# A change to a kernel

A Trainium2 kernel in Tile. Each change is traced through the code before it is run; then its result is given, and at the end why.

## The inputs

From the reference program:

~~~python
D_MODEL = 1024
BATCH = 1
SEQ = 256
DEPTH = 2
DEC_BATCH = 1
DEC_SEQ = 256
PAST_LEN = 128
GRID_W = 64
N_EVEN = (DEPTH + 1) // 2
N_ODD = DEPTH // 2
NA_HEADS = 8
NA_HEAD_DIM = 64
NA_WIDTH = NA_HEADS * NA_HEAD_DIM
NA_WIN_R = 8
NA_WIN_C = 16
SGU_WIDTH = 512
SGU_GROUPS = 4
SGU_GROUP_DIM = SGU_WIDTH // SGU_GROUPS
SGU_CHUNK = 128
MLA_HEADS = 8
MLA_Q_LORA = 256
MLA_KV_LORA = 128
MLA_NOPE = 64
MLA_ROPE = 32
MLA_V = 64
MLA_WIDTH = MLA_HEADS * MLA_V
MLA_Q_BLOCK = 128
ROPE_THETA = 10000.0
CONV_WIDTH = 512
CONV_K = 31
D_FF = 2816
FFN_CONV_K = 3
LN_EPS = 1e-5
RMS_EPS = 1e-6
ALPHA = (2 * DEPTH) ** 0.25
BETA = (8 * DEPTH) ** -0.25
EVEN_IN = 3 * NA_WIDTH + 2 * SGU_WIDTH
EVEN_MIX = NA_WIDTH + SGU_WIDTH
ODD_IN = MLA_Q_LORA + MLA_KV_LORA + MLA_ROPE + 2 * CONV_WIDTH
ODD_MIX = MLA_WIDTH + CONV_WIDTH
kernel_name = 'hybrid_natten_sgu_mla_conformer_encoder'
~~~

The reference program's inputs, by name, type and shape:

~~~text
x_prompt: float32 [1, 256, 1024]
x_sample: float32 [1, 256, 1024]
w_in_even: float32 [1, 1024, 2560]
rpb: float32 [1, 8, 15, 31]
sgu_ln_g: float32 [1, 512]
sgu_ln_b: float32 [1, 512]
sgu_w: float32 [1, 4, 128, 128]
sgu_b: float32 [1, 4, 128]
w_out_even: float32 [1, 1024, 1024]
w_in_odd: float32 [1, 1024, 1440]
q_norm_g: float32 [1, 256]
w_uq: float32 [1, 256, 768]
kv_norm_g: float32 [1, 128]
w_ukv: float32 [1, 128, 1024]
conv_w: float32 [1, 31, 512]
conv_b: float32 [1, 512]
conv_ln_g: float32 [1, 512]
conv_ln_b: float32 [1, 512]
w_out_odd: float32 [1, 1024, 1024]
ffn_w_up: float32 [2, 1024, 5632]
ffn_conv_w: float32 [2, 3, 5632]
ffn_conv_b: float32 [2, 5632]
ffn_w_down: float32 [2, 2816, 1024]
ln1_g: float32 [2, 1024]
ln1_b: float32 [2, 1024]
ln2_g: float32 [2, 1024]
ln2_b: float32 [2, 1024]
~~~

## The kernel

This version passes the check below. Parts that the changes do not touch are left out, as marked.

~~~python
from contextlib import ExitStack
import concourse.bass as bass
import concourse.tile as tile
from concourse import mybir
from concourse.masks import make_identity
# ... lines 6 to 11 stand in the diff
P = 128
D = 1024
KC = 8
S = 256
T = 512
NT = 4
ALPHA = 4.0 ** 0.25
# ... lines 19 to 24 stand in the diff
                  ("fw0", 44 * 4), ("fw1", 44 * 4), ("qg", 2), ("kvg", 1),
                  ("cw", 4 * 32), ("clg", 4), ("clb", 4)):
    PCOL[_name] = (_n, _w)
    _n += _w
NPAR = _n
class Ctx:
    pass
def bcast_rows(ap, offset, n):
    return bass.AP(ap.tensor, offset, [[0, P], [1, n]])
@with_exitstack
def tile_encoder(ctx: ExitStack, tc: tile.TileContext, I, O):
    nc = tc.nc
    const = ctx.enter_context(tc.tile_pool(name="const", bufs=1))
    rawp = ctx.enter_context(tc.tile_pool(name="rawp", bufs=4))
    wp = ctx.enter_context(tc.tile_pool(name="wp", bufs=12))
    actp = ctx.enter_context(tc.tile_pool(name="actp", bufs=30))
# ... lines 41 to 47 stand in the diff
        return f"{s}_{cnt[0]}"
    def act(shape, dt=F32, s="a"):
        return actp.tile(shape, dt, tag="act", name=nm(s))
    def tmp(shape, dt=F32, s="t"):
# ... lines 52 to 61 stand in the diff
        hi = wp.tile([P, 1024], F32R, tag="w", name=nm("whi"))
        nc.scalar.copy(out=hi[:, :n], in_=raw[:, :n])
        lo = wp.tile([P, 1024], F32R, tag="w", name=nm("wlo"))
        nc.vector.tensor_tensor(out=lo[:, :n], in0=raw[:, :n], in1=hi[:, :n].bitcast(F32), op=ALU.subtract)
        return hi, lo
    def split(dst, src, sl=slice(0, 512)):
        nc.scalar.copy(out=dst[:, 0, sl], in_=src)
        nc.vector.tensor_tensor(out=dst[:, 1, sl], in0=src, in1=dst[:, 0, sl].bitcast(F32), op=ALU.subtract)
    ident = const.tile([P, P], F32, name="ident")
    make_identity(nc, ident)
    par = const.tile([P, NPAR], F32, name="par")
    nc.scalar.dma_start(out=par, in_=I["par"])
    epsc = const.tile([P, 3], F32, name="epsc")
    nc.vector.memset(epsc[:, 0:1], LN_EPS)
    nc.vector.memset(epsc[:, 1:2], RMS_EPS)
    nc.vector.memset(epsc[:, 2:3], -0.5)
    def pc(name, i):
        o, _ = PCOL[name]
        return par[:, o + i:o + i + 1]
    def gemm_feat(ps, hi, lo, xT, seqs=(0, 1), n=KC):
        if len(seqs) == 2:
            tsl = slice(0, T)
        else:
            tsl = slice(seqs[0] * S, seqs[0] * S + S)
        for k in range(n):
            xh, xl = xT[k][:, 0, tsl], xT[k][:, 1, tsl]
            wh, wl = hi[:, k * P:(k + 1) * P], lo[:, k * P:(k + 1) * P]
            mm(ps[:, tsl], wh, xh, k == 0, False)
            mm(ps[:, tsl], wh, xl, False, False)
            mm(ps[:, tsl], wl, xh, False, k == n - 1)
    def gemm_tok(pss, xk, t, hi, lo, slices, first, last):
        xh, xl = xk[:, 0, t * P:(t + 1) * P], xk[:, 1, t * P:(t + 1) * P]
        for ps, sl in zip(pss, slices):
            n = sl.stop - sl.start
            mm(ps[:, :n], xh, hi[:, sl], first, False)
            mm(ps[:, :n], xh, lo[:, sl], False, False)
        for ps, sl in zip(pss, slices):
            n = sl.stop - sl.start
            mm(ps[:, :n], xl, hi[:, sl], False, last)
    def rstd_of(var, eps):
        r = small(2, "rstd")
        nc.vector.tensor_scalar(out=r[:, 0:1], in0=var, scalar1=eps, scalar2=None, op0=ALU.add)
        nc.gpsimd.tensor_tensor(out=r[:, 1:2], in0=r[:, 0:1], in1=epsc[:, 2:3], op=ALU.pow)
        return r[:, 1:2]
    def stats(srcs):
        st = sp.tile([P, 2, 6], F32, tag="st", bufs=4, name=nm("st"))
        for i, s_ in enumerate(srcs):
            nc.vector.bn_stats(out=st[:, i, :], in_=s_)
        mv = small(2, "mv")
        nc.vector.bn_aggr(out=mv, in_=st[:, :len(srcs), :])
        return mv[:, 0:1], rstd_of(mv[:, 1:2], LN_EPS)
    def normalize(out, src, mu, rstd):
        nc.vector.tensor_scalar(out=out, in0=src, scalar1=mu, scalar2=rstd, op0=ALU.subtract, op1=ALU.mult)
    xscr = [nc.dram_tensor(f"xscr{i}", (NT, P, D), F32, kind="Internal").ap() for i in range(3)]
# ... lines 116 to 146 stand in the diff
        banks = {}
        for t in range(NT):
# ... lines 149 to 155 stand in the diff
            if q == 1:
                sl = slice(s * S, s * S + S)
                for k in range(KC):
                    if s == 0:
                        xT.append(act([P, 2, T], F32R, "xT"))
                    src = banks[k // 2][:, (k % 2) * S:(k % 2) * S + S]
# ... lines 162 to 214 stand in the diff
            x = act([P, 2, T], F32R, "xT")
            split(x, xr[:, :T])
            xT.append(x)
            hi, lo = wload(I["wug"][k], 1024)
            for c in range(4):
                sl = slice(c * P, (c + 1) * P)
                mm(psu[c], hi[:, sl], x[:, 0, :], k == 0, False)
                mm(psu[c], hi[:, sl], x[:, 1, :], False, False)
                mm(psu[c], lo[:, sl], x[:, 0, :], False, k == KC - 1)
            for t in range(NT):
                gemm_tok([psg[t]], x, t, hi, lo, [slice(512, 1024)], k == 0, k == KC - 1)
        sgr = act([P, 1024], s="sgr")
        nc.gpsimd.dma_start(out=sgr, in_=bcast_rows(I["sgu_rows"], 0, 1024))
        sgb = act([P, 1024], s="sgb")
        nc.gpsimd.dma_start(out=sgb[:, :512], in_=bcast_rows(I["sgu_rows"], 1024, 512))
        nc.gpsimd.dma_start(out=sgb[:, 512:], in_=I["sgu_wT"])
        uT, vt = [], []
        for i in range(2):
            uT.append(act([P, 2, 512], s="uT"))
            vt.append(act([P, 2, 512], s="vt"))
        for c in range(4):
            nc.scalar.activation(out=uT[c // 2][:, c % 2, :], in_=psu[c], func=AF.Gelu_apprx_tanh)
        for t in range(NT):
            v = vt[t // 2][:, t % 2, :]
            nc.scalar.activation(out=v, in_=psg[t], func=AF.Gelu_apprx_tanh)
            mu, rstd = stats([v])
# ... lines 241 to 246 stand in the diff
            for kk in range(2):
                k = 2 * k2 + kk
                for t in range(NT):
                    gemm_tok([psv[t]], xT[k], t, hi, lo, [slice(kk * 512, kk * 512 + 512)], k == 0, k == KC - 1)
# ... lines 251 to 269 stand in the diff
                hi, lo = wload(I["wqk"][:, 2 * p + j].rearrange("p k n -> p (k n)"), 1024)
# ... lines 271 to 357 stand in the diff
            for kk in range(2):
# ... lines 359 to 364 stand in the diff
            a = tmp([P, nh, 32], s="ra")
            b = tmp([P, nh, 32], s="rb")
            nc.vector.tensor_tensor(out=a, in0=src, in1=rope[:, q, 0:1, :].broadcast_to([P, nh, 32]), op=ALU.mult)
            nc.vector.tensor_tensor(out=b[:, :, 0:16], in0=src[:, :, 16:32],
                                    in1=rope[:, q, 1:2, 0:16].broadcast_to([P, nh, 16]), op=ALU.mult)
            nc.vector.tensor_tensor(out=b[:, :, 16:32], in0=src[:, :, 0:16],
# ... lines 371 to 378 stand in the diff
                ss = small(1, "ss")
                nc.scalar.activation(out=c[:, o:o + w], in_=psc[t][:, o:o + w], func=AF.Square, accum_out=ss)
                v = small(1, "v")
                nc.vector.tensor_scalar(out=v, in0=ss, scalar1=1.0 / w, scalar2=None, op0=ALU.mult)
                rstd = rstd_of(v, RMS_EPS)
                nc.vector.tensor_scalar(out=c[:, o:o + w], in0=psc[t][:, o:o + w], scalar1=rstd, scalar2=None,
                                        op0=ALU.mult)
            apply_rope(c[:, None, 384:416], psc[t][:, None, 384:416], t % 2, 1)
            for i in range(3):
                nc.tensor.transpose(ct_ps[i][:, t * P:(t + 1) * P], c[:, i * P:(i + 1) * P], ident)
            nc.tensor.transpose(ct_ps[3][0:32, t * P:(t + 1) * P], c[:, 384:416], ident)
        for i in range(3):
            xv = tmp([P, 512], s="cv")
# ... lines 392 to 468 stand in the diff
        last_up = None
        banks = {}
        order = [[(0, 1)], ] + [[(j,)] for j in range(2, NPAIR)]
        loaded = {}
        def conv(ps, ch):
            c = tmp([P, 2, S], s="cv")
            pv = ps.rearrange("p (s t) -> p s t", s=2)
            nc.scalar.activation(out=c, in_=pv, func=AF.Identity, scale=pc(fw, ch * 4 + 1), bias=pc(fw, ch * 4 + 3))
            nc.vector.scalar_tensor_tensor(out=c[:, :, 1:S], in0=pv[:, :, 0:S - 1], scalar=pc(fw, ch * 4),
                                           in1=c[:, :, 1:S], op0=ALU.mult, op1=ALU.add)
            nc.vector.scalar_tensor_tensor(out=c[:, :, 0:S - 1], in0=pv[:, :, 1:S], scalar=pc(fw, ch * 4 + 2),
                                           in1=c[:, :, 0:S - 1], op0=ALU.mult, op1=ALU.add)
            return c
        def evac(j, psg, psv):
            cg = conv(psg, 2 * j)
            cv = conv(psv, 2 * j + 1)
            nc.scalar.activation(out=cg, in_=cg, func=AF.Silu)
            nc.vector.tensor_tensor(out=cg, in0=cg, in1=cv, op=ALU.mult)
            g = act([P, 2, T], F32R, "gT")
            split(g, cg.rearrange("p s t -> p (s t)"))
            gT.append(g)
        def load(j):
            out = []
            for v in range(2):
                hi, lo = wload(wu[:, j, v].rearrange("p k n -> p (k n)"), 1024)
                out.append((bank(pA, "up"), hi, lo))
            return out
        head = [load(0), load(1)]
        for s in range(2):
            for hd in head:
                for ps, hi, lo in hd:
# ... lines 500 to 512 stand in the diff
                gemm_tok([psB[t]], gT[k], t, *w0[k], halves[1:], k == 0, False)
        psA = [bank(pA, "dn0") for _ in range(NT)]
        for k in range(2):
            for t in range(NT):
                gemm_tok([psA[t]], gT[k], t, *w0[k], halves[:1], k == 0, False)
        NL = 4
        after = None
        for k in range(2, NPAIR - NL):
            w = wload(wd[k], 1024)
# ... lines 522 to 528 stand in the diff
            for i in range(NL):
                gemm_tok([psA[t], psB[t]], gT[NPAIR - NL + i], t, *w[i], halves, False, i == NL - 1)
# ... lines 531 to 549 stand in the diff
        nc.vector.tensor_tensor(out=res.x[t], in0=res.x[t], in1=res.rows[1], op=ALU.add)
        nc.sync.dma_start(out=O["y"][t], in_=res.x[t])
def layout(inp):
    import numpy as np
    f = {k: np.asarray(v) for k, v in inp.items()}
    a = {}
    x = np.concatenate([f["x_prompt"][0], f["x_sample"][0]], axis=0)
    a["x"] = x.reshape(NT, P, D)
    a["xT"] = x.T.reshape(KC, P, T)
    wi = f["w_in_even"][0]
    a["wug"] = wi[:, 1536:2560].reshape(KC, P, 1024)
    a["wv"] = wi[:, 1024:1536].reshape(KC, P, 512).transpose(1, 0, 2)
    a["wqk"] = wi[:, :1024].reshape(KC, P, 2, 4, P).transpose(1, 3, 2, 0, 4).reshape(P, 8, KC, P)
    for i, n in enumerate(("w_out_even", "w_out_odd")):
        a[f"wout{i}"] = f[n][0].reshape(KC, P, 2, 512).transpose(1, 2, 0, 3)
    for l in range(2):
        a[f"wup{l}"] = f["ffn_w_up"][l].reshape(KC, P, 2, NPAIR, P).transpose(1, 3, 2, 0, 4)
        a[f"wdn{l}"] = f["ffn_w_down"][l].reshape(NPAIR, P, D)
    wo = f["w_in_odd"][0]
    a["wglu"] = wo[:, 416:].reshape(KC, P, 2, 4, P).transpose(1, 3, 2, 0, 4)
    a["wc"] = wo[:, :416].reshape(KC, P, 416).transpose(1, 0, 2)
    a["wuq"] = f["w_uq"][0].reshape(2, P, 768).transpose(1, 0, 2)
    a["wukv"] = f["w_ukv"][0].reshape(P, 8, 2, 64).transpose(0, 2, 1, 3).reshape(P, 1024)
    def cols(v):
        return v.reshape(-1, P).T
    par = []
    for n in ("ln1_g0", "ln1_b0", "ln2_g0", "ln2_b0", "ln1_g1", "ln1_b1"):
        par.append(cols(f[n[:-1]][int(n[-1])]))
    for l in range(2):
        w = np.concatenate([f["ffn_conv_w"][l], f["ffn_conv_b"][l][None]], axis=0)
        w = w.reshape(4, 2, NPAIR, P).transpose(3, 2, 1, 0)
        par.append(w.reshape(P, -1))
    par.append(cols(f["q_norm_g"][0]))
    par.append(cols(f["kv_norm_g"][0]))
    w = np.concatenate([f["conv_w"][0], f["conv_b"][0][None]], axis=0)
    par.append(w.reshape(32, 4, P).transpose(2, 1, 0).reshape(P, -1))
    par.append(cols(f["conv_ln_g"][0]))
    par.append(cols(f["conv_ln_b"][0]))
    a["par"] = np.concatenate(par, axis=1)
    a["rows"] = np.stack([f["ln1_g"][0], f["ln1_b"][0], f["ln2_g"][0], f["ln2_b"][0],
                          f["ln1_g"][1], f["ln1_b"][1], f["ln2_g"][1], f["ln2_b"][1]])
    a["sgu_rows"] = np.concatenate([f["sgu_ln_g"][0], f["sgu_ln_b"][0], f["sgu_b"][0].reshape(-1)])[None]
    a["sgu_wT"] = f["sgu_w"][0].transpose(2, 0, 1).reshape(P, 512)
    rp = np.pad(f["rpb"][0][:, 4:11], ((0, 0), (0, 0), (48, 48)), mode="edge")
    win = np.lib.stride_tricks.sliding_window_view(rp, 64, axis=2)
    a["rpb"] = win[:, :, ::-1, :].transpose(2, 0, 1, 3)
    c = np.arange(64)
    c0 = np.clip(c - 8, 0, 48)
    ok = (c[None, :] >= c0[:, None]) & (c[None, :] < c0[:, None] + 16)
    m = np.where(ok, np.float32(0), np.float32(-1e30)).astype(np.float32)
    a["mask"] = np.concatenate([m, m], axis=0)
    pos = np.arange(S, dtype=np.float32)
# ... lines 602 to 604 left out
    r = np.stack([np.concatenate([co, co], 1), np.concatenate([-si, si], 1)], axis=1)
    a["rope"] = r.reshape(2, P, 2, 32).transpose(1, 0, 2, 3).astype(np.float32)
    return {k: np.ascontiguousarray(v) for k, v in a.items()}
def kernel(**inputs):
# ... lines 609 to 613 left out
    I = {k: nc.dram_tensor("in_" + k, v.shape, mybir.dt.from_np(v.dtype), kind="ExternalInput").ap()
         for k, v in arrays.items()}
    O = {"y": nc.dram_tensor("out_y", (NT, P, D), F32, kind="ExternalOutput").ap()}
    with tile.TileContext(nc) as tc:
        tile_encoder(tc, I, O)
    r = run_bass_kernel_spmd(nc, [{"in_" + k: v for k, v in arrays.items()}], core_ids=[0])
    y = np.asarray(r.results[0]["out_y"]).reshape(2, 1, S, D)
    return y[0], y[1]
~~~

## The check

Each version is built for the chip and then run in the instruction-level simulator with its race detector on. The run must end, and the outputs must be finite and agree with the reference within bounds. A version can fail by a data race, a semaphore race, a deadlock, NaN or inf, wrong values, a read of memory that it has not written, or a refusal by the build. The simulator fills memory that was never written with NaN and refuses most reads of bytes that still belong to an earlier tile. Tile gives a tile its slot at its first write; tiles of one tag take their slots in the order in which the code first writes them, while other ready work may be reordered; a deadlock over slots is found when the kernel is built. The race detector takes semaphore waits and drains, with what follows from them, as order. Queue order serves between TensorE's matmuls and transposes, except in the row-tile case below; on another engine it does not order a compute instruction's write after an earlier compute instruction's read, whatever the distance. It also counts as data races, when nothing orders them, two engines on one PSUM bank and 32-partition quadrant, reads included; two matmuls from different row tiles of one tiling mode into one bank and quadrant; and two Pool instructions in which different Q7 cores both read or both write the same 16 partitions, the cores being counted from each operand's start partition. A wait on an engine's compute instruction covers its earlier compute instructions. Most reads of SBUF or PSUM bytes last written under another tensor's name are refused, padding included.

## Change 1, to the kernel above

~~~diff
--- before.py
+++ after.py
@@ -6,6 +6,7 @@
 from concourse._compat import with_exitstack
 F32 = mybir.dt.float32
 F32R = mybir.dt.float32r
+BF16 = mybir.dt.bfloat16
 AF = mybir.ActivationFunctionType
 ALU = mybir.AluOpType
 AX = mybir.AxisListType
@@ -19,6 +20,7 @@
 LN_EPS = 1e-5
 RMS_EPS = 1e-6
 NPAIR = 22
+NPOOL = 12
 PCOL = {}
 _n = 0
 for _name, _w in (("ln1_g0", 8), ("ln1_b0", 8), ("ln2_g0", 8), ("ln2_b0", 8), ("ln1_g1", 8), ("ln1_b1", 8),
@@ -41,7 +43,8 @@
     tp = ctx.enter_context(tc.tile_pool(name="tp", bufs=8))
     sp = ctx.enter_context(tc.tile_pool(name="sp", bufs=24))
     pA = ctx.enter_context(tc.tile_pool(name="pA", bufs=4, space=bass.MemoryType.PSUM))
-    pB = ctx.enter_context(tc.tile_pool(name="pB", bufs=4, space=bass.MemoryType.PSUM))
+    pB = ctx.enter_context(tc.tile_pool(name="pB", bufs=2, space=bass.MemoryType.PSUM))
+    pC = ctx.enter_context(tc.tile_pool(name="pC", bufs=2, space=bass.MemoryType.PSUM))
     cnt = [0]
     def nm(s):
         cnt[0] += 1
@@ -52,10 +55,23 @@
         return tp.tile(shape, dt, tag="tmp", name=nm(s))
     def small(w, s="s"):
         return sp.tile([P, w], F32, tag="small", name=nm(s))
+    class Ring:
+        def __init__(self, n, s):
+            self.t = [act([P, 2, 512], s=s) for _ in range(n)]
+            self.i = 0
+        def get(self):
+            j = self.i % (2 * len(self.t))
+            self.i += 1
+            return self.t[j // 2][:, j % 2, :].rearrange("p (a k) -> p a k", a=2)
     def bank(pool, s="ps"):
         return pool.tile([P, 512], F32, tag="b", name=nm(s))
+    last_mm = [None]
     def mm(out, lhsT, rhs, first, last):
-        nc.tensor.matmul(out=out, lhsT=lhsT, rhs=rhs, start=first, stop=last)
+        last_mm[0] = nc.tensor.matmul(out=out, lhsT=lhsT, rhs=rhs, start=first, stop=last)
+    def after_mm(ins, m):
+        tc.add_manual_dep(ins.ins, m.ins.name,
+                          mybir.DependencyInfo(mybir.DependencyClass.Sync, mybir.DependencyReason.DATA),
+                          reason="paced")
     def wload(src, n):
         raw = rawp.tile([P, 1024], F32, tag="raw", name=nm("raw"))
         nc.sync.dma_start(out=raw[:, :n], in_=src)
@@ -116,31 +132,35 @@
     class Res:
         def __init__(self, src, gi, after):
             self.x = []
+            self.sm = [small(4, "sm") for _ in range(NT)]
             self.rows = act([P, 1024], s="rowg"), act([P, 1024], s="rowb")
-            self.r = [None] * NT
             for t in range(NT):
                 x = act([P, 1024], s="xres")
-                ins = nc.gpsimd.dma_start(out=x, in_=src[t])
-                self.dep(ins, after)
+                after_mm(nc.gpsimd.dma_start(out=x, in_=src[t]), after)
                 self.x.append(x)
             for row, j in zip(self.rows, (0, 1)):
-                ins = nc.gpsimd.dma_start(out=row, in_=bcast_rows(I["rows"], (2 * gi + j) * D, D))
-                self.dep(ins, after)
-        def dep(self, ins, after):
-            if after is not None:
-                tc.add_manual_dep(ins.ins, after.ins.name,
-                                  mybir.DependencyInfo(mybir.DependencyClass.Sync, mybir.DependencyReason.DATA),
-                                  reason="late residual")
+                after_mm(nc.gpsimd.dma_start(out=row, in_=bcast_rows(I["rows"], (2 * gi + j) * D, D)), after)
         def add(self, t, ps, half):
             sl = slice(half * 512, half * 512 + 512)
             nc.vector.scalar_tensor_tensor(out=self.x[t][:, sl], in0=self.x[t][:, sl], scalar=ALPHA, in1=ps,
-                                           op0=ALU.mult, op1=ALU.add)
+                                           op0=ALU.mult, op1=ALU.add, accum_out=self.sm[t][:, half:half + 1])
+        def stat(self, t):
+            sm, x = self.sm[t], self.x[t]
+            nc.vector.tensor_scalar(out=sm[:, 2:3], in0=sm[:, 0:1], scalar1=sm[:, 1:2], scalar2=-1.0 / D,
+                                    op0=ALU.add, op1=ALU.mult)
+            junk = tmp([P, 1024], BF16, s="junk")
+            nc.scalar.activation(out=junk, in_=x, func=AF.Square, bias=sm[:, 2:3], accum_out=sm[:, 3:4])
+            v = small(2, "v")
+            nc.vector.tensor_scalar(out=v[:, 0:1], in0=sm[:, 3:4], scalar1=1.0 / D, scalar2=LN_EPS,
+                                    op0=ALU.mult, op1=ALU.add)
+            nc.gpsimd.tensor_tensor(out=v[:, 1:2], in0=v[:, 0:1], in1=epsc[:, 2:3], op=ALU.pow)
+            return sm[:, 2:3], v[:, 1:2]
         def norm(self, t):
             x = self.x[t]
-            mu, rstd = stats([x[:, 0:512], x[:, 512:1024]])
-            normalize(x, x, mu, rstd)
-        def affine(self, t):
-            nc.gpsimd.tensor_tensor(out=self.x[t], in0=self.x[t], in1=self.rows[0], op=ALU.mult)
+            nmu, rstd = self.stat(t)
+            nc.vector.tensor_scalar(out=x, in0=x, scalar1=nmu, scalar2=rstd, op0=ALU.add, op1=ALU.mult)
+        def affine(self, t, after):
+            after_mm(nc.gpsimd.tensor_tensor(out=self.x[t], in0=self.x[t], in1=self.rows[0], op=ALU.mult), after)
             nc.gpsimd.tensor_tensor(out=self.x[t], in0=self.x[t], in1=self.rows[1], op=ALU.add)
     def ln_to_feat(res, gname, bname, scr):
         xT = []
@@ -149,7 +169,7 @@
             s, q = divmod(t, 2)
             res.norm(t)
             if q == 0:
-                banks = [bank(pB, "lnT") for _ in range(4)]
+                banks = [bank(pB if i < 2 else pC, "lnT") for i in range(4)]
             for k in range(KC):
                 nc.tensor.transpose(banks[k // 2][:, (k % 2) * S + q * P:(k % 2) * S + q * P + P],
                                     res.x[t][:, k * P:(k + 1) * P], ident)
@@ -162,53 +182,49 @@
                     g, b = pc(gname, k), pc(bname, k)
                     xv = tmp([P, S], s="xv")
                     nc.scalar.activation(out=xv, in_=src, func=AF.Identity, scale=g, bias=b)
-                    nc.vector.tensor_copy(out=xT[k][:, 0, sl], in_=xv)
+                    nc.scalar.activation(out=xT[k][:, 0, sl], in_=src, func=AF.Identity, scale=g, bias=b)
                     nc.vector.tensor_tensor(out=xT[k][:, 1, sl], in0=xv, in1=xT[k][:, 0, sl].bitcast(F32),
                                             op=ALU.subtract)
-        for t in range(NT):
-            res.affine(t)
-            nc.gpsimd.dma_start(out=scr[t], in_=res.x[t])
-        return xT
-    def out_proj(wname, mixT, groups, src, gi, after, late=()):
-        res = Res(src, gi, after)
-        W = I[wname]
-        full = [slice(0, 512)]
-        def load(half, g):
+        def spill():
+            for t in range(NT):
+                res.affine(t, last_mm[0])
+                nc.gpsimd.dma_start(out=scr[t], in_=res.x[t])
+        return xT, spill
+    class OutProj:
+        def __init__(self, wname, mixT, g0, g1):
+            self.W, self.mixT, self.g = I[wname], mixT, (g0, g1)
+            self.ps = [None, None]
+        def load(self, half, g):
             out = {}
             for j in range(0, 4, 2):
-                hi, lo = wload(W[:, half, g[j]:g[j] + 2, :].rearrange("p k n -> p (k n)"), 1024)
+                hi, lo = wload(self.W[:, half, g[j]:g[j] + 2, :].rearrange("p k n -> p (k n)"), 1024)
                 for jj in range(2):
                     out[g[j] + jj] = (hi[:, jj * 512:(jj + 1) * 512], lo[:, jj * 512:(jj + 1) * 512])
             return out
-        g0, g1 = groups
-        ps0 = [bank(pA, "op0") for _ in range(NT)]
-        w = load(0, g0)
-        for k in g0:
-            for t in range(NT):
-                gemm_tok([ps0[t]], mixT[k], t, w[k][0], w[k][1], full, k == g0[0], False)
-        for f in late:
-            f()
-        ps1 = [bank(pB, "op1") for _ in range(NT)]
-        w = load(1, g0)
-        for k in g0:
-            for t in range(NT):
-                gemm_tok([ps1[t]], mixT[k], t, w[k][0], w[k][1], full, k == g0[0], False)
-        w = load(0, g1)
-        for k in g1:
-            for t in range(NT):
-                gemm_tok([ps0[t]], mixT[k], t, w[k][0], w[k][1], full, False, k == g1[-1])
-        for t in range(NT):
-            res.add(t, ps0[t], 0)
-        w = load(1, g1)
-        for t in range(NT):
-            for k in g1:
-                gemm_tok([ps1[t]], mixT[k], t, w[k][0], w[k][1], full, False, k == g1[-1])
-            res.add(t, ps1[t], 1)
-        return res
+        def step(self, k, t, half, w):
+            gemm_tok([self.ps[half][t]], self.mixT[k], t, w[k][0], w[k][1], [slice(0, 512)],
+                     k == self.g[0][0], k == self.g[1][-1])
+        def first(self, half):
+            self.ps[half] = [bank(pA, "op0") for _ in range(NT)] if half == 0 else dn_banks()
+            w = self.load(half, self.g[0])
+            for k in self.g[0]:
+                for t in range(NT):
+                    self.step(k, t, half, w)
+        def second(self, src, gi):
+            res = Res(src, gi, last_mm[0])
+            w = [self.load(h, self.g[1]) for h in range(2)]
+            for t in range(NT):
+                for h in range(2):
+                    for k in self.g[1]:
+                        self.step(k, t, h, w[h])
+                    res.add(t, self.ps[h][t], h)
+            return res
+    def dn_banks():
+        return [bank(pB if t < 2 else pC, "dn1") for t in range(NT)]
     def even_mixer():
         xT = []
         psu = [bank(pA, "u") for _ in range(4)]
-        psg = [bank(pB, "g") for _ in range(4)]
+        psg = dn_banks()
         for k in range(KC):
             xr = rawp.tile([P, 1024], F32, tag="raw", name=nm("xraw"))
             nc.sync.dma_start(out=xr[:, :T], in_=I["xT"][k])
@@ -241,6 +257,33 @@
             normalize(v, v, mu, rstd)
             nc.gpsimd.tensor_tensor(out=v, in0=v, in1=sgr[:, 0:512], op=ALU.mult)
             nc.gpsimd.tensor_tensor(out=v, in0=v, in1=sgr[:, 512:1024], op=ALU.add)
+        mask = const.tile([P, 64], F32, name="mask")
+        nc.gpsimd.dma_start(out=mask, in_=I["mask"])
+        mixT = [None] * 8
+        biases = []
+        for p in range(4):
+            bias = act([P, 2, 2, 4, 64], s="bias")
+            for qt in range(2):
+                for rr in range(2):
+                    rq = 2 * qt + rr
+                    nc.gpsimd.dma_start(out=bias[rr * 64:rr * 64 + 64, :, qt].rearrange("p h r c -> p h (r c)"),
+                                        in_=I["rpb"][:, 2 * p:2 * p + 2, 3 - rq:7 - rq, :].rearrange(
+                                            "p h r c -> p h (r c)"))
+            bv = bias.rearrange("p a b c d -> p (a b c) d")
+            nc.gpsimd.tensor_tensor(out=bv, in0=bv, in1=mask[:, None, :].broadcast_to([P, 16, 64]), op=ALU.add)
+            biases.append(bias)
+        def sgu(g):
+            ps = bank(pC, "sg")
+            for n in range(NT):
+                mm(ps[:, n * P:(n + 1) * P], vt[n // 2][:, n % 2, g * P:(g + 1) * P],
+                   sgb[:, 512 + g * P:512 + (g + 1) * P], True, True)
+            m = tmp([P, 512], s="sgm")
+            nc.vector.tensor_tensor(out=m.rearrange("p (n q) -> p n q", n=4),
+                                    in0=ps.rearrange("p (n q) -> p n q", n=4),
+                                    in1=sgb[:, None, g * P:(g + 1) * P].broadcast_to([P, 4, P]), op=ALU.add)
+            nc.vector.tensor_tensor(out=m, in0=m, in1=uT[g // 2][:, g % 2, :], op=ALU.mult)
+            mixT[4 + g] = act([P, 2, T], F32R, "mixT")
+            split(mixT[4 + g], m)
         psv = [bank(pA, "v") for _ in range(NT)]
         for k2 in range(4):
             hi, lo = wload(I["wv"][:, 2 * k2:2 * k2 + 2, :].rearrange("p k n -> p (k n)"), 1024)
@@ -251,19 +294,11 @@
         V = [act([P, 2, 512], s="V") for _ in range(2)]
         for t in range(NT):
             nc.scalar.copy(out=V[t // 2][:, t % 2, :], in_=psv[t])
-        mask = const.tile([P, 64], F32, name="mask")
-        nc.gpsimd.dma_start(out=mask, in_=I["mask"])
-        mixT = [None] * 8
+        for g in range(4):
+            sgu(g)
+        er, PTr = Ring(2, "er"), Ring(2, "PTr")
         for p in range(4):
-            bias = act([P, 2, 2, 4, 64], s="bias")
-            for qt in range(2):
-                for rr in range(2):
-                    rq = 2 * qt + rr
-                    nc.gpsimd.dma_start(out=bias[rr * 64:rr * 64 + 64, :, qt].rearrange("p h r c -> p h (r c)"),
-                                        in_=I["rpb"][:, 2 * p:2 * p + 2, 3 - rq:7 - rq, :].rearrange(
-                                            "p h r c -> p h (r c)"))
-            bv = bias.rearrange("p a b c d -> p (a b c) d")
-            nc.gpsimd.tensor_tensor(out=bv, in0=bv, in1=mask[:, None, :].broadcast_to([P, 16, 64]), op=ALU.add)
+            bias = biases[p]
             qk = act([P, 2, T], s="qk")
             for j in range(2):
                 ps = bank(pA, "qk")
@@ -271,87 +306,96 @@
                 gemm_feat(ps, hi, lo, xT)
                 nc.scalar.copy(out=qk[:, j, :], in_=ps)
             mixT[p] = act([P, 2, T], F32R, "mixT")
-            def post(ps, h, bias=bias):
-                sc = tmp([P, 2, S], s="sc")
+            def post(ps, h, sc, bias=bias):
                 nc.vector.scalar_tensor_tensor(out=sc, in0=ps, scalar=0.125,
                                                in1=bias[:, h].rearrange("p a r c -> p a (r c)"),
                                                op0=ALU.mult, op1=ALU.add)
                 return sc
             attention(p, lambda h: qk[h * 64:(h + 1) * 64, 0, :], lambda h: qk[h * 64:(h + 1) * 64, 1, :],
-                      V, mixT[p], post, 1.0)
-        for g in range(4):
-            ps = bank(pA, "sg")
-            for n in range(NT):
-                mm(ps[:, n * P:(n + 1) * P], vt[n // 2][:, n % 2, g * P:(g + 1) * P],
-                   sgb[:, 512 + g * P:512 + (g + 1) * P], True, True)
-            m = tmp([P, 512], s="sgm")
-            nc.vector.tensor_tensor(out=m.rearrange("p (n q) -> p n q", n=4),
-                                    in0=ps.rearrange("p (n q) -> p n q", n=4),
-                                    in1=sgb[:, None, g * P:(g + 1) * P].broadcast_to([P, 4, P]), op=ALU.add)
-            nc.vector.tensor_tensor(out=m, in0=m, in1=uT[g // 2][:, g % 2, :], op=ALU.mult)
-            mixT[4 + g] = act([P, 2, T], F32R, "mixT")
-            split(mixT[4 + g], m)
-        return out_proj("wout0", mixT, ([4, 5, 6, 7], [0, 1, 2, 3]), I["x"], 0, None)
-    def attention(p, qh, kh, V, mix, post, scale):
+                      V, mixT[p], post, er, PTr)
+        flush_pv()
+        op = OutProj("wout0", mixT, [4, 5, 6, 7], [0, 1, 2, 3])
+        op.first(0)
+        op.first(1)
+        return op.second(I["x"], 0)
+    pend = []
+    def attention(p, qh, kh, V, mix, post, er, PTr):
         for s in range(2):
-            PT = act([P, 2, 2, S], s="PT")
+            PT = [PTr.get(), PTr.get()]
             pss = [bank(pB, "s").rearrange("p (a k) -> p a k", a=2) for _ in range(2)]
             for qt in range(2):
                 for h in range(2):
                     mm(pss[h][:, qt, :], qh(h)[:, s * S + qt * P:s * S + qt * P + P], kh(h)[:, s * S:s * S + S],
                        True, True)
             for h in range(2):
-                sc = post(pss[h], h)
-                mx = small(2, "mx")
-                nc.vector.tensor_reduce(out=mx, in_=sc, axis=AX.X, op=ALU.max)
+                e = er.get()
+                sc = post(pss[h], h, e)
                 nmx = small(2, "nmx")
-                nc.vector.tensor_scalar(out=nmx, in0=mx, scalar1=-scale, scalar2=None, op0=ALU.mult)
+                nc.vector.tensor_reduce(out=nmx, in_=sc, axis=AX.X, op=ALU.max, negate=True)
                 rs = small(2, "rs")
-                e = tmp([P, 2, S], s="e")
                 for qt in range(2):
-                    nc.scalar.activation(out=e[:, qt, :], in_=sc[:, qt, :], func=AF.Exp, scale=scale,
+                    nc.scalar.activation(out=e[:, qt, :], in_=sc[:, qt, :], func=AF.Exp,
                                          bias=nmx[:, qt:qt + 1], accum_out=rs[:, qt:qt + 1])
                 ri = small(2, "ri")
                 nc.vector.reciprocal(out=ri, in_=rs)
                 for qt in range(2):
                     nc.gpsimd.tensor_scalar(out=e[:, qt, :], in0=e[:, qt, :], scalar1=ri[:, qt:qt + 1], scalar2=None,
                                             op0=ALU.mult)
-                pt = bank(pB, "pt")
+                pt = bank(pC, "pt")
                 for kc in range(2):
                     for qt in range(2):
                         nc.tensor.transpose(pt[:, (2 * kc + qt) * P:(2 * kc + qt + 1) * P],
                                             e[:, qt, kc * P:(kc + 1) * P], ident)
-                nc.scalar.copy(out=PT[:, h], in_=pt.rearrange("p (k q) -> p k q", k=2))
-            pv = bank(pB, "pv")
-            for kc in range(2):
-                for h in range(2):
-                    mm(pv[h * 64:(h + 1) * 64, :S], V[s][:, kc, (2 * p + h) * 64:(2 * p + h + 1) * 64], PT[:, h, kc, :],
-                       kc == 0, kc == 1)
-            split(mix, pv[:, :S], slice(s * S, s * S + S))
-    def odd_mixer(xT):
-        CT = 4
-        dpad = []
-        for i in range(CT):
+                nc.scalar.copy(out=PT[h], in_=pt.rearrange("p (k q) -> p k q", k=2))
+            def pv_stage(s=s, PT=PT):
+                pv = bank(pC, "pv")
+                for kc in range(2):
+                    for h in range(2):
+                        mm(pv[h * 64:(h + 1) * 64, :S], V[s][:, kc, (2 * p + h) * 64:(2 * p + h + 1) * 64],
+                           PT[h][:, kc, :], kc == 0, kc == 1)
+                split(mix, pv[:, :S], slice(s * S, s * S + S))
+            flush_pv()
+            pend.append(pv_stage)
+    def flush_pv():
+        while pend:
+            pend.pop()()
+    def odd_mixer(xT, spill):
+        dpad = [None] * 4
+        def glu(idx, by_seq):
             pss = []
-            for j in range(2):
-                ps = bank(pA, "glu")
-                hi, lo = wload(I["wglu"][:, i, j].rearrange("p k n -> p (k n)"), 1024)
-                pss.append((ps, hi, lo))
-            if i < 2:
+            for i in idx:
+                for j in range(2):
+                    hi, lo = wload(I["wglu"][:, i, j].rearrange("p k n -> p (k n)"), 1024)
+                    pss.append((bank(pA, "glu"), hi, lo))
+            if by_seq:
                 for s in range(2):
                     for ps, hi, lo in pss:
                         gemm_feat(ps, hi, lo, xT, (s,))
             else:
                 for ps, hi, lo in pss:
                     gemm_feat(ps, hi, lo, xT)
-            sg = tmp([P, 512], s="sig")
-            nc.scalar.activation(out=sg, in_=pss[1][0], func=AF.Sigmoid)
-            d = act([P, 2, S + 30], s="dpad")
-            nc.gpsimd.memset(d[:, :, 0:15], 0.0)
-            nc.gpsimd.memset(d[:, :, S + 15:S + 30], 0.0)
-            nc.vector.tensor_tensor(out=d[:, :, 15:15 + S], in0=pss[0][0].rearrange("p (s t) -> p s t", s=2),
-                                    in1=sg.rearrange("p (s t) -> p s t", s=2), op=ALU.mult)
-            dpad.append(d)
+            for n, i in enumerate(idx):
+                sg = tmp([P, 512], s="sig")
+                nc.scalar.activation(out=sg, in_=pss[2 * n + 1][0], func=AF.Sigmoid)
+                d = act([P, 2, S + 30], s="dpad")
+                nc.gpsimd.memset(d[:, :, 0:15], 0.0)
+                nc.gpsimd.memset(d[:, :, S + 15:S + 30], 0.0)
+                nc.vector.tensor_tensor(out=d[:, :, 15:15 + S], in0=pss[2 * n][0].rearrange("p (s t) -> p s t", s=2),
+                                        in1=sg.rearrange("p (s t) -> p s t", s=2), op=ALU.mult)
+                dpad[i] = d
+            for i in idx:
+                if i % 2 == 0:
+                    acc.append(act([P, 2, 2, S], s="acc"))
+                    acc2.append(act([P, 2, 2, S], s="acc2"))
+                a, a2 = acc[-1][:, i % 2], acc2[-1][:, i % 2]
+                nc.vector.tensor_scalar(out=a, in0=dpad[i][:, :, 0:S], scalar1=pc("cw", i * 32),
+                                        scalar2=pc("cw", i * 32 + 31), op0=ALU.mult, op1=ALU.add)
+                nc.scalar.activation(out=a2, in_=dpad[i][:, :, 31 - NPOOL:31 - NPOOL + S], func=AF.Copy,
+                                     scale=pc("cw", i * 32 + 31 - NPOOL))
+        acc, acc2 = [], []
+        pr_ring = Ring(1, "pr")
+        glu((0, 1), True)
+        spill()
         psc = [bank(pA, "c") for _ in range(NT)]
         for k2 in range(4):
             hi, lo = wload(I["wc"][:, 2 * k2:2 * k2 + 2, :].rearrange("p k n -> p (k n)"), 832)
@@ -359,6 +403,7 @@
                 k = 2 * k2 + kk
                 for t in range(NT):
                     gemm_tok([psc[t]], xT[k], t, hi, lo, [slice(kk * 416, kk * 416 + 416)], k == 0, k == KC - 1)
+        glu((2,), False)
         rope = const.tile([P, 2, 2, 32], F32, name="rope")
         nc.gpsimd.dma_start(out=rope, in_=I["rope"])
         def apply_rope(out, src, q, nh):
@@ -371,8 +416,8 @@
                                     in1=rope[:, q, 1:2, 16:32].broadcast_to([P, nh, 16]), op=ALU.mult)
             nc.vector.tensor_tensor(out=out, in0=a, in1=b, op=ALU.add)
         cT = [act([P, 2, T], F32R, "cT") for _ in range(3)]
-        krT = act([P, T], s="krT")
-        ct_ps = [bank(pB, "cT") for _ in range(4)]
+        kT = [act([P, 2, T], s="kT") for _ in range(4)]
+        ct_ps = dn_banks()
         for t in range(NT):
             c = tmp([P, 416], s="cn")
             for i, (o, w) in enumerate(((0, 256), (256, 128))):
@@ -392,77 +437,84 @@
             g = pc("qg", i) if i < 2 else pc("kvg", 0)
             nc.scalar.activation(out=xv, in_=ct_ps[i], func=AF.Copy, scale=g)
             split(cT[i], xv)
-        nc.scalar.copy(out=krT[64:96, :], in_=ct_ps[3][0:32, :])
+        for i in range(4):
+            nc.scalar.copy(out=kT[i][64:96, :, :], in_=ct_ps[3][0:32, None, :].broadcast_to([32, 2, T]))
         wq = [wload(I["wuq"][:, k, :], 768) for k in range(2)]
         qT = [act([P, 2, T], s="qT") for _ in range(4)]
-        kT = [act([P, 2, T], s="kT") for _ in range(4)]
-        qtoks = []
         for t in range(NT):
             qtok = act([P, 8, 96], s="qtok")
             for hf in range(2):
-                ps = bank(pA, "q")
+                ps = bank(pB, "q")
                 for k in range(2):
                     gemm_tok([ps], cT[k], t, wq[k][0], wq[k][1], [slice(hf * 384, hf * 384 + 384)], k == 0, k == 1)
                 pv = ps[:, :384].rearrange("p (h d) -> p h d", h=4)
                 nc.scalar.copy(out=qtok[:, hf * 4:hf * 4 + 4, 0:64], in_=pv[:, :, 0:64])
                 apply_rope(qtok[:, hf * 4:hf * 4 + 4, 64:96], pv[:, :, 64:96], t % 2, 4)
-            qtoks.append(qtok)
+                ps = bank(pC, "qt")
+                for h in range(4):
+                    nc.tensor.transpose(ps[0:96, h * P:(h + 1) * P], qtok[:, hf * 4 + h, :], ident)
+                for h2 in range(2):
+                    nc.scalar.activation(out=qT[hf * 2 + h2][0:96, :, t * P:(t + 1) * P],
+                                         in_=ps[0:96, h2 * S:h2 * S + S].rearrange("p (h q) -> p h q", h=2),
+                                         func=AF.Copy, scale=96 ** -0.5)
         wkv = wload(I["wukv"], 1024)
         V = [act([P, 2, 512], s="V1") for _ in range(2)]
         for t in range(NT):
-            ps = bank(pA, "v1")
+            ps = bank(pB, "v1")
             gemm_tok([ps], cT[2], t, wkv[0], wkv[1], [slice(512, 1024)], True, True)
             nc.scalar.copy(out=V[t // 2][:, t % 2, :], in_=ps)
         for h in range(8):
-            ps = bank(pA, "k1")
+            ps = bank(pC, "k1")
             wh, wl = wkv[0][:, h * 64:(h + 1) * 64], wkv[1][:, h * 64:(h + 1) * 64]
             mm(ps[0:64, :], wh, cT[2][:, 0, :], True, False)
             mm(ps[0:64, :], wh, cT[2][:, 1, :], False, False)
             mm(ps[0:64, :], wl, cT[2][:, 0, :], False, True)
             nc.scalar.copy(out=kT[h // 2][0:64, h % 2, :], in_=ps[0:64, :])
-            nc.scalar.copy(out=kT[h // 2][64:96, h % 2, :], in_=krT[64:96, :])
-            ps = bank(pB, "q1")
-            for t in range(NT):
-                nc.tensor.transpose(ps[0:96, t * P:(t + 1) * P], qtoks[t][:, h, :], ident)
-            nc.vector.tensor_copy(out=qT[h // 2][0:96, h % 2, :], in_=ps[0:96, :])
+        er, PTr = Ring(2, "er"), Ring(2, "PTr")
         mixT = [None] * 8
         for p in range(4):
             mixT[p] = act([P, 2, T], F32R, "mixT")
             attention(p, lambda h: qT[p][0:96, h, :], lambda h: kT[p][0:96, h, :], V, mixT[p],
-                      lambda ps, h: ps, 96 ** -0.5)
-        acc = []
-        for i in range(CT):
-            a = act([P, 2, S], s="acc")
-            nc.vector.tensor_scalar(out=a, in0=dpad[i][:, :, 0:S], scalar1=pc("cw", i * 32), scalar2=pc("cw", i * 32 + 31),
-                                    op0=ALU.mult, op1=ALU.add)
-            for j in range(1, 31):
+                      lambda ps, h, e: ps, er, PTr)
+            if p == 0:
+                glu((3,), False)
+        flush_pv()
+        op = OutProj("wout1", mixT, [0, 1, 2, 3], [4, 5, 6, 7])
+        op.first(0)
+        for i in range(4):
+            a, a2 = acc[i // 2][:, i % 2], acc2[i // 2][:, i % 2]
+            for j in range(1, 31 - NPOOL):
                 nc.vector.scalar_tensor_tensor(out=a, in0=dpad[i][:, :, j:j + S], scalar=pc("cw", i * 32 + j), in1=a,
                                                op0=ALU.mult, op1=ALU.add)
-            acc.append(a)
+            for j in range(32 - NPOOL, 31):
+                pr = pr_ring.get()
+                nc.scalar.activation(out=pr, in_=dpad[i][:, :, j:j + S], func=AF.Copy, scale=pc("cw", i * 32 + j))
+                nc.gpsimd.tensor_tensor(out=a2, in0=a2, in1=pr, op=ALU.add)
+            nc.vector.tensor_tensor(out=a, in0=a, in1=a2, op=ALU.add)
         def conv_ln():
-            back = [bank(pB, "cb") for _ in range(2)]
             for c in range(4):
                 mixT[4 + c] = act([P, 2, T], F32R, "mixT")
             ns = []
             for t in range(NT):
                 s, q = divmod(t, 2)
-                ps = bank(pB, "ct")
+                ps = bank(pC, "ct")
                 for c in range(4):
-                    nc.tensor.transpose(ps[:, c * P:(c + 1) * P], acc[c][:, s, q * P:(q + 1) * P], ident)
+                    nc.tensor.transpose(ps[:, c * P:(c + 1) * P], acc[c // 2][:, c % 2, s, q * P:(q + 1) * P], ident)
                 mu, rstd = stats([ps])
                 n = tmp([P, 512], s="cnm")
                 normalize(n, ps, mu, rstd)
                 ns.append(n)
             for c in range(4):
-                ps = bank(pB, "cb")
+                ps = bank(pC, "cb")
                 for t in range(NT):
                     nc.tensor.transpose(ps[:, t * P:(t + 1) * P], ns[t][:, c * P:(c + 1) * P], ident)
                 y = tmp([P, 512], s="cy")
                 nc.scalar.activation(out=y, in_=ps, func=AF.Silu, scale=pc("clg", c), bias=pc("clb", c))
                 split(mixT[4 + c], y)
         conv_ln()
-        return out_proj("wout1", mixT, ([0, 1, 2, 3], [4, 5, 6, 7]), xscr[1], 2, None)
-    def ffn(l, xT, src, gi):
+        op.first(1)
+        return op.second(xscr[1], 2)
+    def ffn(l, xT, spill, src, gi):
         wu, wd = I[f"wup{l}"], I[f"wdn{l}"]
         fw = f"fw{l}"
         gT = []
@@ -500,13 +552,14 @@
                     gemm_feat(ps, hi, lo, xT, (s,))
         for j in range(2):
             evac(j, head[j][0][0], head[j][1][0])
+        spill()
         for j in range(2, NPAIR):
             hd = load(j)
             for ps, hi, lo in hd:
                 gemm_feat(ps, hi, lo, xT)
             evac(j, hd[0][0], hd[1][0])
         halves = (slice(0, 512), slice(512, 1024))
-        psB = [bank(pB, "dn1") for _ in range(NT)]
+        psB = dn_banks()
         w0 = [wload(wd[k], 1024) for k in range(2)]
         for k in range(2):
             for t in range(NT):
@@ -522,7 +575,7 @@
             for t in range(NT):
                 gemm_tok([psA[t], psB[t]], gT[k], t, *w, halves, False, False)
             if k == 10:
-                after = nc_last()
+                after = last_mm[0]
         res = Res(src, gi, after)
         w = [wload(wd[k], 1024) for k in range(NPAIR - NL, NPAIR)]
         for t in range(NT):
@@ -531,19 +584,13 @@
             res.add(t, psA[t], 0)
             res.add(t, psB[t], 1)
         return res
-    last_mm = [None]
-    _mm = mm
-    def mm(out, lhsT, rhs, first, last):
-        last_mm[0] = nc.tensor.matmul(out=out, lhsT=lhsT, rhs=rhs, start=first, stop=last)
-    def nc_last():
-        return last_mm[0]
     res = even_mixer()
-    xT = ln_to_feat(res, "ln1_g0", "ln1_b0", xscr[0])
-    res = ffn(0, xT, xscr[0], 1)
-    xT = ln_to_feat(res, "ln2_g0", "ln2_b0", xscr[1])
-    res = odd_mixer(xT)
-    xT = ln_to_feat(res, "ln1_g1", "ln1_b1", xscr[2])
-    res = ffn(1, xT, xscr[2], 3)
+    xT, spill = ln_to_feat(res, "ln1_g0", "ln1_b0", xscr[0])
+    res = ffn(0, xT, spill, xscr[0], 1)
+    xT, spill = ln_to_feat(res, "ln2_g0", "ln2_b0", xscr[1])
+    res = odd_mixer(xT, spill)
+    xT, spill = ln_to_feat(res, "ln1_g1", "ln1_b1", xscr[2])
+    res = ffn(1, xT, spill, xscr[2], 3)
     for t in range(NT):
         res.norm(t)
         nc.vector.tensor_tensor(out=res.x[t], in0=res.x[t], in1=res.rows[0], op=ALU.mult)
~~~

### Trace

1. The diff, hunk by hunk.
 - Constants: `BF16` and `NPOOL = 12` are added.
 - Pools: `pB` goes from 4 banks to 2, and a new `pC` has 2; `pA` stays at 4 (tag `b` in each).
 - Helpers: `Ring` hands out half tiles of tag `act`; `mm` now records `last_mm`; `after_mm` adds a Sync edge.
 - `Res`: `sm` tiles (tag `small`), sums through `accum_out`, `stat` with a BF16 `junk` (tag `tmp`), paced `affine`.
 - `ln_to_feat`: banks from `pB`/`pC`, `spill` returned as a closure.
 - `OutProj` replaces `out_proj`; `dn_banks` takes 2 from `pB` and 2 from `pC`.
 - `even_mixer`: biases are loaded up front, `sgu` moves ahead of attention.
 - `attention`: rings, a negated max, a deferred `pv_stage`.
 - `odd_mixer`: `glu` is called for (0,1), (2,) and (3,) at three places; `qt` transposes per half; the conv is split over Vector, Scalar and Pool.
 - `ffn`: `spill()` after the head; the call sites follow.

2. SBUF space. `actp` is 30 x 4096, `wp` 12 x 4096, `rawp` 4 x 4096, `tp` 8 x 2048: 204800 bytes. `junk` is 1024 x 2 = 2048 bytes, so `tp` does not grow. Constants come to about 3.5 KB and `sp` to about 1 KB, near 209300 against about 212,800 (the Trainium skill, SBUF page, gives about 208 KiB usable). PSUM: 4 + 2 + 2 = 8 banks. It fits.

3. `Res` arithmetic. `sm[:, 2:3]` = (s0 + s1) * (-1/D) = -mean. Square with that bias sums (x - mean)^2 into `sm[:, 3:4]`; `v` becomes (ss/D + eps)^-0.5; `norm` adds -mean and multiplies. Columns 0 and 1 are written by the two `add` calls first. The values agree.

4. Rings in attention. `PTr` has 4 halves. s=0 takes halves 0 and 1, s=1 takes 2 and 3, and `flush_pv()` issues the s=0 reads before the next call takes halves 0 and 1 again. The closure keeps its own `p`, `V` and `mix`, with `s` and `PT` as defaults. Even heads write `e` through `post` and then Exp in place; odd heads pass `ps` through, with 96^-0.5 already put into `qT`. `nmx` is -max in both. Closed.

5. Query layout. Half `hf`, head `h` goes to columns `h * P`; `h2 * S` selects heads 2*h2 and 2*h2+1, which land in `qT[hf * 2 + h2]` at index 0 and 1. Head number 4*hf + 2*h2 + h matches `qT[p][0:96, h, :]`. `kT` rows 64:96 come from `ct_ps[3]`, rows 0:64 from the `k1` copies; all 96 are written before attention.

6. Conv taps. `a` takes tap 0 with the bias, then `range(1, 19)`, i.e. 1 to 18. `a2` starts with tap 19 and adds `range(20, 31)`. That is 31 taps, each once. `acc[-1]` for i=3 is the tile appended at i=2. Correct.

7. Act slots in the FFN. `xT` 8 + `gT` 22 = 30, the old tile set `x` 4 + `rows` 2 being freed by `spill()`, which waits only for head matmuls. When gT[1] is there, 8 + 6 + 2 = 16. No block.

8. Act slots in the odd mixer at p=0: `xT` 8, `dpad` 3, `acc` 2, `acc2` 2, `kT` 4, `qT` 4, `V` 2, `er` 2, `PTr` 2, `mixT[0]` 1 = 30 once `cT` and `qtok` are gone. `dpad[3]` would be the 31st, but the `glu((3,), False)` matmuls, which end the use of `xT`, do not need it; its memset follows their release. Tight, but it closes.

9. PSUM in `odd_mixer`, call by call. `glu((0, 1), True)` takes 4 `pA` banks and its evacuation (`sig`, then `dpad`) frees them. Next `psc = [bank(pA, "c") for _ in range(NT)]` fills all 4 slots. Each is written by the `wc` matmuls. Its readers are only in the later loop:
 `nc.scalar.activation(out=c[:, o:o + w], in_=psc[t][:, o:o + w], func=AF.Square, accum_out=ss)`, the following `tensor_scalar` into `c`, and `apply_rope(c[:, None, 384:416], psc[t]...)`.
 Between them the diff puts `glu((2,), False)`, which calls `bank(pA, "glu")` twice. So can these two banks get a slot? Only when two `psc` tiles are released, i.e. after their `cn` reads. Those reads are later in the code, yet other ready work may be reordered ahead, so this alone is not yet a cycle.

10. Can the `cn` reads go ahead? The first of them writes `c = tmp([P, 416], s="cn")`, tag `tmp`. Every reader of `psc[t]` writes either this tile or, in `apply_rope`, `a` and `b`, which are `tmp` too. In `glu((2,), False)` stands, earlier in the code, `sg = tmp([P, 512], s="sig")` with first write
 `nc.scalar.activation(out=sg, in_=pss[2 * n + 1][0], func=AF.Sigmoid)`.
 Tiles of one tag are first written in code order, so `cn` for t=0 cannot take its slot before `sg` of i=2, however many of the 8 `tmp` slots are free.

11. The chain by hand. `sg` (i=2) needs pss[1], the second `glu` bank. That bank is the sixth `pA` tile counted from psc[0] with 4 slots, so it needs two of the four `psc` tiles released; even the first `glu` bank needs one release. psc[t] is released after its Square and scaling into `cn` t and its rope reads, and `cn` 0 is the first of these `cn` tiles to be written. `cn` 0 must come after `sg`. So `sg` -> `glu` bank -> `psc` release -> `cn` 0 -> `sg`: a cycle.

12. Is there a way out? No other tile holds `pA` at that point whose release would help: `glu((0, 1))` has already given way to the four `psc` tiles. The `psc` tiles cannot end earlier, since `cn` reads all four. The earlier code ran all of its `glu` iterations before `psc`, so each `sig` preceded the `psc` allocation and no such cycle existed. Here the order `psc` matmuls, then `glu((2,))`, then `cn`, is what closes it.

13. Remaining places. `glu((3,), False)` after p=0 finds `pA` free, as attention uses `pB` and `pC`. `OutProj.first(0)` takes `pA` after that; `conv_ln` uses `pC` only, before `first(1)` takes `dn_banks()`. `second` holds 8 of 12 `w` slots. No further fault appears.

14. Weighing. The cycle of step 11 does not depend on timing: four slots, four held tiles, and the tag order of `tmp` suffice. It is found when the kernel is built, before any value is computed. The forecast is a deadlock over slots in `odd_mixer`, between `pA` and tag `tmp`.

Verdict before the run: it deadlocks (chance of passing: 5 in 100).

### Result

The version deadlocked.

~~~text
DeadlockException: Deadlock detected!
Tile glu_723_4649 (needed by I-4657, InstMatmult from kernel.py::70) is waiting for a slot of tag 'b' of pool 'pA' (bufs=4); all of that tag's slots are held by c_704_4519, c_705_4520, c_706_4521, c_707_4522.
Tile whi_876_5201 (needed by I-5202, InstTensorCopy from kernel.py::79) is waiting for a slot of tag 'w' of pool 'wp' (bufs=12); all of that tag's slots are held by whi_721_4645, whi_725_4652, whi_783_4854, whi_786_4860, whi_829_5042, whi_872_5194, wlo_722_4647, wlo_726_4654, wlo_784_4856, wlo_787_4862, wlo_830_5044, wlo_873_5196.
Tile raw_1000_5864 (needed by I-5865, InstDMACopy from kernel.py::77) is waiting for a slot of tag 'raw' of pool 'rawp' (bufs=4); all of that tag's slots are held by raw_875_5199, raw_955_5534, raw_958_5540, raw_997_5858.
If the tiles on a line above must be live at the same time, raise bufs= for their tag or give some of them another tag.
  line 664, in kernel: with tile.TileContext(nc) as tc:
~~~

## Trying a fix

Step 11 found this fault: glu_723_4649 is the first bank of `glu((2,), False)`, and c_704_4519 to c_707_4522 are the four `psc` tiles. The wp and raw lines follow behind it. A repair must give that call banks outside `pA`; `pB` is idle until `ct_ps`.

~~~diff
--- before.py
+++ after.py
@@ -362,10 +362,10 @@
     def odd_mixer(xT, spill):
         dpad = [None] * 4
-        def glu(idx, by_seq):
+        def glu(idx, by_seq, pool=pA):
             pss = []
             for i in idx:
                 for j in range(2):
                     hi, lo = wload(I["wglu"][:, i, j].rearrange("p k n -> p (k n)"), 1024)
-                    pss.append((bank(pA, "glu"), hi, lo))
+                    pss.append((bank(pool, "glu"), hi, lo))
             if by_seq:
                 for s in range(2):
@@ -404,5 +404,5 @@
                 for t in range(NT):
                     gemm_tok([psc[t]], xT[k], t, hi, lo, [slice(kk * 416, kk * 416 + 416)], k == 0, k == KC - 1)
-        glu((2,), False)
+        glu((2,), False, pB)
         rope = const.tile([P, 2, 2, 32], F32, name="rope")
         nc.gpsimd.dma_start(out=rope, in_=I["rope"])
~~~

The two `glu` banks fit the two `pB` slots, so `sig` no longer waits for `psc`, and `cn` can follow it. `ct_ps` then waits only for the `glu` evacuation, which needs none of its own results. PSUM stays at 8 banks. Later, `wq`, `wkv` and `glu((3,), False)` hold at most 10 of 12 weight slots. The tight count of 30 `act` tiles, or a value or race fault hidden so far, remains the risk. Chance of passing: 71 in 100.

The patched version passed the check.

The pass confirms that moving the `glu((2,), False)` banks to `pB` cures the fault, with no manual dependency added and the change's order kept, though the patched version was not run on a chip. "A repair must give that call banks outside `pA`" is too strong: moving the call ahead of the `psc` banks or behind the `cn` loop would break this cycle too, though neither was run. The patch gives up some slack: `ct_ps` now waits for those `pB` banks to be evacuated.

## Why change 1 failed

The deciding rule comes from the check's text: tiles of one tag are first written in code order, so free `tmp` slots do not let `cn` pass `sg`. That link is not printed in the message, but it follows from the lines and agrees with the pass. The build stopped while ordering instructions, so no program exists.

The trace in hindsight. Steps 9 to 11 decided it, and they hold. Step 4's "Even heads" and "odd heads" is wrong as worded: the split is by mixer, since in `even_mixer` every head writes `e` through `post`, and in `odd_mixer` every head passes `ps` through.

Step 8's count holds: its listed tiles sum to 30, with the `acc` and `acc2` of i=2 among them, and `pr_ring`, a `Ring(1, "pr")` tile, is first written only in the conv loop, so it has no slot at that point. The patched version keeps these `act` tiles and their order, and its pass bears out that they close.

Step 13's "No further fault appears" is borne out too: `glu((3,), False)` stays after p=0 with banks from `pA`, and the patched version passed.

To carry over. When a block that takes banks of a tag is moved between the fill and the drain of that tag's slots, check whether the drain's output shares another tag with a tile that the moved block writes earlier in the code from those banks; if so, the two tag orders can close a cycle.
